# A change to a kernel

A Trainium2 kernel in raw Bass. Each change is traced through the code before it is run; then its result is given, and at the end why.

## The inputs

From the reference program:

~~~python
D_MODEL = 2048
BATCH = 1
SEQ = 256
DEPTH = 1
DEC_BATCH = 8
DEC_SEQ = 1
PAST_LEN = 2048
PAGE_SIZE = 128
A_GROUPS = 8
A_GROUP_DIM = D_MODEL // 16
A_WIDTH = A_GROUPS * A_GROUP_DIM
CHUNK = 128
B_HEADS = 8
B_HEAD_K = 128
B_HEAD_V = D_MODEL // 16
B_KW = B_HEADS * B_HEAD_K
B_VW = B_HEADS * B_HEAD_V
HGRN_CHUNK = 64
N_EXPERTS = 16
N_EXPERT_GROUPS = 4
EXPERTS_PER_GROUP = N_EXPERTS // N_EXPERT_GROUPS
TOP_K = 2
D_FF = D_MODEL // 2
ALPHA = (2.0 * DEPTH) ** 0.25
BETA = (8.0 * DEPTH) ** -0.25
LN_EPS = 1e-5
IN_COLS = 2 * A_WIDTH + 2 * B_KW + 2 * B_VW + 2 * D_MODEL
kernel_name = "hybrid_sgu_hgrn2_grouped_moe_deepnorm_step"
_drawn_inputs = setup_inputs
def setup_inputs(seed: int = 0) -> dict:
    key = jax.random.key(seed)
    ks = jax.random.split(key, 24)
    f32 = jnp.float32
    def nrm(k, shape, scale):
        return scale * jax.random.normal(k, shape, f32)
    return {
        "x_prompt": nrm(ks[0], (BATCH, SEQ, D_MODEL), 1.0),
        "x_sample": nrm(ks[1], (DEC_BATCH, DEC_SEQ, D_MODEL), 1.0),
        "state_hgrn": nrm(ks[2], (DEPTH, DEC_BATCH, B_HEADS, B_HEAD_K, B_HEAD_V), 0.5),
        "w_in": nrm(ks[3], (DEPTH, D_MODEL, IN_COLS), D_MODEL ** -0.5),
        "sgu_ln_g": 1.0 + nrm(ks[4], (DEPTH, A_WIDTH), 0.02),
        "sgu_ln_b": nrm(ks[5], (DEPTH, A_WIDTH), 0.02),
        "w_s": nrm(ks[6], (DEPTH, A_GROUPS, CHUNK, CHUNK), CHUNK ** -0.5),
        "b_s": 1.0 + nrm(ks[7], (DEPTH, A_GROUPS, CHUNK), 0.1),
        "lb_logits": nrm(ks[8], (DEPTH, B_KW), 0.5),
        "hgrn_norm_g": 1.0 + nrm(ks[9], (DEPTH, B_VW), 0.02),
        "w_out_a": nrm(ks[10], (DEPTH, A_WIDTH, D_MODEL), BETA * A_WIDTH ** -0.5),
        "w_out_b": nrm(ks[11], (DEPTH, B_VW, D_MODEL), BETA * B_VW ** -0.5),
        "w_o": nrm(ks[12], (DEPTH, D_MODEL, D_MODEL), BETA * D_MODEL ** -0.5),
        "ln1_g": 1.0 + nrm(ks[13], (DEPTH, D_MODEL), 0.02),
        "ln1_b": nrm(ks[14], (DEPTH, D_MODEL), 0.02),
        "router_w": nrm(ks[15], (D_MODEL, N_EXPERTS), D_MODEL ** -0.5),
        "router_b": nrm(ks[16], (N_EXPERTS,), 0.01),
        "w_gate": nrm(ks[17], (DEPTH, N_EXPERTS, D_MODEL, D_FF), D_MODEL ** -0.5),
        "w_up": nrm(ks[18], (DEPTH, N_EXPERTS, D_MODEL, D_FF), D_MODEL ** -0.5),
        "w_down": nrm(ks[19], (DEPTH, N_EXPERTS, D_FF, D_MODEL), BETA * D_FF ** -0.5),
        "ln2_g": 1.0 + nrm(ks[20], (DEPTH, D_MODEL), 0.02),
        "ln2_b": nrm(ks[21], (DEPTH, D_MODEL), 0.02),
    }
def setup_inputs(seed=0):
    import zlib
    import numpy as np
    out = dict(_drawn_inputs(seed))
    spreads = {}
    factors = {'sgu_ln_g': 22.142,
     'sgu_ln_b': 21.312,
     'hgrn_norm_g': 23.339,
     'ln2_g': 23.55,
     'ln2_b': 22.71,
     'router_b': 2.805,
     'b_s': 4.107}
    for name, (base, spread) in spreads.items():
        noise = np.random.default_rng([zlib.crc32(name.encode()), seed]).standard_normal(out[name].shape)
        drawn = base * np.exp(spread * noise) if base else spread * noise
        out[name] = __import__('jax').numpy.asarray(drawn.astype(out[name].dtype))
    for name, factor in factors.items():
        out[name] = (out[name] * factor).astype(out[name].dtype)
    return out
~~~

## The kernel

This version passes the check below. Parts that the changes do not touch are left out, as marked.

~~~python
from contextlib import ExitStack
import numpy as np
import concourse.bass as bass
from concourse import mybir
F32 = mybir.dt.float32
F32R = mybir.dt.float32r
I32 = mybir.dt.int32
ALU = mybir.AluOpType
ACT = mybir.ActivationFunctionType
AX = mybir.AxisListType
P = 128
D = 2048
NP_ = 256
NS = 8
T = NP_ + NS
KD = D // P
H = 8
W = H * P
FF = D // 2
E = 16
EG = 4
G4 = E // EG
CAP = 64
NOV = (2 * T) // CAP
NOVP = NOV // 2
NPAIR = E // 2
NITEM = E + NOV + 2
ALPHA = 2.0 ** 0.25
EPS = 1e-5
SLOT = 4096
FAR = 8192.0
TINY = 1e-30
GROUPS = [("f", 24, 8), ("q", 16, 8), ("i", 32, 8), ("v", 8, 8), ("g", 40, 8), ("u", 0, 8), ("ga", 48, 16), ("gb", 64, 16)]
N_IN = 80
N_OUT = 32
Q_OUT = N_OUT // 2
QUANTA = N_IN + Q_OUT + KD
QW = KD * P
UNITS = 24
W_FREE = 0
ONCE = 10
UNIT_ORDER = [(0, p, q) for p in (0, 1) for q in range(4)] + [(1, 0, 0), (1, 0, 1)] + [(0, 2, q) for q in range(4)] + [(1, p, q) for p in range(3) for q in range(4) if (p, q) not in ((0, 0), (0, 1))]
LEVELS = 8
N_SC = 9
WARM_UP = 15
CUTS = (0, 2, 4, 6, 8, 10, 13, 16)
CHUNKS = len(CUTS) - 1
KEEP_WARM = 20
FIRST = 3
BLK = 32
NEAR = 6
def start_of(name):
    n = 0
    for g, _, k in GROUPS:
        if g == name:
            return n
        n += k
    raise KeyError(name)
TILE_COL = [first + j for _, first, tiles in GROUPS for j in range(tiles)]
def tiles_done(q):
    return q + 1 if q < N_IN else N_IN + 2 * (q - N_IN + 1) if q < N_IN + Q_OUT else q + 1 + Q_OUT
def build(nc, x_t, w_in, ws_t, w00, b_s, lng, lnb, lbl, normg, state, woa, wob, wo, ln1g, ln1b, rw, rb,
          wg, wu, wd, ln2g, ln2b, y, st_p, st_s, v_s):
    with ExitStack() as ctx:
        def sem(name):
            return ctx.enter_context(nc.semaphore(name))
        HT = H * T
        where = [16512]
        def place(name, shape):
            words = int(np.prod(shape[1:]))
            t = nc.alloc_sbuf_tensor_at(name, shape, F32, offset=where[0])
            at_byte = where[0]
            where[0] += (words * 4 + 31) // 32 * 32
            return t, at_byte
        def parts(name, shape, at_byte):
            return nc.alloc_sbuf_tensor_at(name, shape, F32R, offset=at_byte)
        low, low_b = place("ring_low", [P, 4, SLOT])
        low_end, _ = place("low_end", [P, 2 * HT - SLOT])
        high, high_b = place("ring_high", [P, 4, SLOT])
        xt, xt_b = place("xt", [P, KD, T])
        reg_uv, uv_b = place("reg_uv", [P, 3 * HT])
        reg_pk, pk_b = place("reg_pk", [P, 2 * HT])
        reg_qg, qg_b = place("reg_qg", [P, 2 * HT])
        def ring_slot(s):
            return low[:, s, :] if s < 4 else high[:, s - 4, :]
        def by_block(slot):
            return slot.rearrange("p (k n) -> p k n", k=8)
        def slot_of(m):
            return m % 8
        FIRST_SLOT = {0: 3, 2: 4, 3: 5, 4: 6, 5: 7, 6: 0, 8: 1, 1: 2}
        def first_slot(m):
            return FIRST_SLOT[m]
        def refill_slot(m):
            return first_slot(8 if m == ONCE + 7 else m - ONCE)
        def two_slots(s):
            return low[:, s:s + 2, :] if s < 4 else high[:, s - 4:s - 2, :]
        low_words = low[:, :, :].rearrange("p s w -> p (s w)")
        raw_at = [0, QW, 2 * QW, 4 * QW]
        raw_w = [low_words[:, a:a + QW] for a in raw_at]
        w_lo = [parts(f"w_lo{n}", [P, QW], low_b + 4 * a) for n, a in enumerate(raw_at)]
        w_hi = [parts(f"w_hi{n}", [P, QW], at_byte)[:, :] for n, at_byte in enumerate((low_b + 4 * 3 * QW, low_b + 4 * 5 * QW, high_b + 4 * 13312))]
        w_early = [parts(f"w_early{a}", [P, QW], qg_b + 4 * a * HT) for a in range(2)]
        def hi_of(q):
            if FIRST <= q < FIRST + 2:
                return w_early[q - FIRST][:, :]
            return w_hi[q % 3 if q < N_IN + Q_OUT else q % 2]
        raw_early = reg_uv[:, 2 * HT:2 * HT + QW]
        lo_early = parts("lo_early", [P, QW], uv_b + 4 * 2 * HT)
        first_raw = low_words[:, 0:FIRST * QW].rearrange("p (k n) -> p k n", k=KD)
        lo_first = parts("lo_first", [P, FIRST * QW], low_b)[:, :].rearrange("p (k n) -> p k n", k=KD)
        def raw_of(q):
            return raw_early if q == FIRST + 1 else raw_w[q % 4]
        def lo_of(q):
            return lo_early[:, :] if q == FIRST + 1 else w_lo[q % 4][:, :]
        def chunk(buf, c):
            return buf.rearrange("p (k n) -> p k n", k=KD)[:, CUTS[c]:CUTS[c + 1], :]
        def chunk_of(buf, q, c):
            return buf[:, CUTS[c]:CUTS[c + 1], P * q:P * q + P]
        def raw_count(q):
            return q // 4 + (1 if q % 4 >= FIRST else 0)
        x_lo = parts("x_lo", [P, KD, T], low_b + 4 * 3 * SLOT)
        x_hi = parts("x_hi", [P, KD, T], xt_b)
        y_parts = parts("y_parts", [P, 2, 2, H, T], high_b)
        m_hi = parts("m_hi", [P, KD, T], pk_b)
        m_lo = parts("m_lo", [P, KD, T], qg_b)
        def fm(region, at, tiles):
            return region[:, at:at + tiles * T].rearrange("p (k t) -> p k t", t=T)
# ... lines 128 to 153 left out
        v_dram = nc.dram_tensor("sample_v", [H, NS, P], F32, kind="Internal").ap()
# ... lines 155 to 157 left out
        def by_row(rows, tt, c):
            return x1[rows, tt, 1024 * (c // 2):1024 * (c // 2) + 1024].rearrange("t (w p) -> t w p", w=8)[:, :, 64 * (c % 2):64 * (c % 2) + 64]
        def natural(tt, rows, c):
            return by_row(rows, tt, c).rearrange("t w p -> t p w")
        def by_eight(bank):
            return bank.rearrange("t (p w) -> t w p", w=8)
# ... lines 164 to 173 left out
        def by_hidden(bank):
            return bank.rearrange("s (f w) -> s w f", w=4)
# ... lines 176 to 183 left out
        before = reg_qg[:, 2 * D:2 * D + P]
# ... lines 185 to 187 left out
        def take(n):
            a = at[0]
            at[0] += n
            return small[:, a:a + n]
# ... lines 192 to 209 left out
        plan = take(1 + NOV).bitcast(I32)
        own = take(2 * NS).rearrange("p (c b) -> p c b", b=NS)
        group_sum = take(E)
        assert at[0] <= 648, at
# ... lines 214 to 218 left out
        def rtake(n):
            a = rat[0]
            rat[0] += n
            return rt[:, a:a + n]
        def t3(n=E):
            return rtake(3 * n).rearrange("p (a e) -> p a e", a=3)
# ... lines 225 to 236 left out
        more, number, which, wtmp = (rtake(4 * E).rearrange("p (e b) -> p e b", b=4) for _ in range(4))
# ... lines 238 to 245 left out
        def halves(buf, h, side):
            return buf[:, :, 0:NP_].rearrange("p k (b w x) -> p k b w x", w=2, x=h)[:, :, :, side, :]
        def packed(h, side):
            if h < 32:
                return halves(z, h, side)
            return z[:, :, P * side:P * side + P].rearrange("p k (b x) -> p k b x", x=h)
        def total(buf, h, side):
            return halves(buf, h, side)[:, :, :, h - 1:h].broadcast_to([P, H, NP_ // (2 * h), h])
        psum = [ctx.enter_context(nc.psum_tensor(f"bank{b}", [P, 512], F32)) for b in range(8)]
        x_in = [sem(f"x_in{q}") for q in range(CHUNKS - 1)]; side_in = sem("side_in"); par_in = sem("par_in"); ws_ready = sem("ws_ready"); ln1_in = sem("ln1_in"); router_in = sem("router_in")
        landed = [sem(f"landed{s}") for s in range(8)]; both_landed = x_in[1:5]
        w_used = sem("w_used"); once_in = {7: sem("once_in7"), 9: sem("once_in9")}
        x_in.append(once_in[7])
# ... lines 259 to 285 left out
        DIAG_AT, I_TR_AT, V_TR_AT = I0 + 1, (I0 + 5, V0), (V0 + 4, V0 + 8)
        LEVEL_AT = [I0 + 4, V0 + 1, V0 + 5, V0 + 10, V0 + 15, V0 + 18, V0 + 21, V0 + 24]
        KFIN_AT, STATE_AT = GA0 + 2, GA0 + 4
        SAMPLE_AT = STATE_AT + 1
        PROD_AT = SAMPLE_AT + 2
        OUT_AT = PROD_AT + 2
        assert PROD_AT + H <= GB0
        SGU_AT = OUT_AT + H - 1
        NORM_AT = SGU_AT + 4
        SUMS_AT = 8
        Y_AT = NORM_AT + 6
        block = ctx.enter_context(nc.Block())
        @block.sync
        def _(sp):
# ... lines 300 to 302 left out
            def two_units(experts, m):
                a, part, q = UNIT_ORDER[m]
                rows = (FF if part == 2 else D) // 2
                return (wg, wu, wd)[part][experts[a], (q // 2) * rows:(q // 2 + 1) * rows, :].rearrange("(p k) n -> p (k n)", p=P)
            def weights(experts, m):
                at_col = SLOT * (UNIT_ORDER[m][2] % 2)
                return two_units(experts, m)[:, at_col:at_col + SLOT]
            def first_unit(m):
                sp.dma_start(ring_slot(first_slot(m)), weights((0, 1), m)).then_inc(landed[first_slot(m)], 16)
            def once_unit(m):
                sp.dma_start(once[m], weights((0, 1), m)).then_inc(once_in[m], 16)
            for q in range(FIRST, QUANTA):
                if q >= FIRST + 2:
                    sp.wait_ge(gemm, max(FIRST, tiles_done(q - 4)))
                if q < N_IN:
                    col = TILE_COL[q] * P
                    src, kk = w_in[:, col:col + P], KD
                elif q < N_IN + Q_OUT:
                    j = (q - N_IN) // 2
                    src, kk = (woa, wob)[(q - N_IN) % 2][:, 2 * P * j:2 * P * (j + 1)], H
                else:
                    j = q - N_IN - Q_OUT
                    src, kk = wo[:, P * j:P * (j + 1)], KD
                sp.dma_start(raw_of(q).rearrange("p (k n) -> p k n", k=kk),
                             src.rearrange("(k p) n -> p k n", p=P)).then_inc(raw_in[q % 4], 16)
                if q == N_IN + 8:
                    sp.dma_start(xt[:, :, :], x_t.rearrange("(k p) t -> p k t", p=P)).then_inc(x_again_in, 16)
                j = q - N_IN - Q_OUT
                if j >= 4 and j % 2 == 0 and j <= 12:
                    sp.wait_ge(gemm, N_IN + N_OUT)
                    first_unit((0, 2, 3, 4, 5)[j // 2 - 2])
            for done, m in ((KD - 2, 6), (KD - 1, 8), (KD, 1)):
                sp.wait_ge(gemm, N_IN + N_OUT + done)
                first_unit(m)
            sp.wait_ge(raw_mm, 1)
            once_unit(7)
            once_unit(9)
            def expert_pair(i, experts, first=False, last=False):
                for m in range(ONCE, ONCE + 8) if first else ():
                    back = 10 if m < ONCE + 7 else 9
                    s = refill_slot(m)
                    sp.wait_ge(w_used, W_FREE + m - back + 1)
                    sp.dma_start(ring_slot(s), weights(experts, m)).then_inc(landed[s], 16)
                for m in range(ONCE + 8 if first else 0, UNITS - 4 if last else UNITS, 2):
                    s = slot_of(m)
                    sp.wait_ge(w_used, i * UNITS + (W_FREE + m - 6))
                    sp.dma_start(two_slots(s), two_units(experts, m)).then_inc(both_landed[s // 2], 16)
                for m in range(UNITS - 4, UNITS) if last else ():
                    s, q = slot_of(m), m % 4
                    sp.wait_ge(w_used, i * UNITS + (W_FREE + m - 7))
                    src = wd[experts[1], :, 512 * q:512 * q + 512].rearrange("(k p) n -> p k n", p=P)
                    if m < UNITS - 1:
                        sp.dma_start(by_block(ring_slot(s)), src).then_inc(landed[s], 16)
                    else:
                        sp.dma_start(by_block(ring_slot(s))[:, 0:4, :], src[:, 0:4, :]).then_inc(landed[s], 16)
                        sp.dma_start(by_block(ring_slot(s))[:, 4:8, :], src[:, 4:8, :]).then_inc(half_in, 16)
            expert_pair(0, (0, 1), first=True)
            with sp.Fori(1, NPAIR - 1) as i:
                expert_pair(i, (i * 2, i * 2 + 1))
            expert_pair(NPAIR - 1, (E - 2, E - 1), last=True)
            sp.wait_ge(plan_ready, 1)
            pairs = sp.value_load(plan[0:1, 0:1], min_val=0, max_val=NOVP)
            with sp.If(pairs > 0):
                sp.wait_ge(gain_ev, 4)
                sp.wait_ge(xg_ready, 7)
                with sp.Fori(0, pairs) as j:
                    e0 = sp.value_load(plan[0:1, bass.ds(j * 2 + 1, 1)], min_val=0, max_val=E - 1)
                    e1 = sp.value_load(plan[0:1, bass.ds(j * 2 + 2, 1)], min_val=0, max_val=E - 1)
                    expert_pair(j + NPAIR, (e0, e1))
            sp.wait_ge(w_used, pairs * UNITS + ((NPAIR - 1) * UNITS + W_FREE + 20))
            for a, par in enumerate((ln2g, ln2b)):
                for nn in range(4):
                    sp.dma_start(ln2q[32 * nn:32 * nn + 32, a, :], par[512 * nn:512 * nn + 512].partition_broadcast(32)).then_inc(ln2q_in, 16)
            def store(tt, c, made):
                sp.wait_ge(ya_ready if tt else y_ready, made)
                sp.dma_start(y[P * tt:P * tt + P, 512 * c:512 * c + 512], acc[:, tt, 512 * c:512 * c + 512]).then_inc(y_out, 16)
            store(0, 0, 1)
# ... lines 380 to 391 left out
        def _(pool):
            n = [0]
            def link(ins):
                n[0] += 1
                ins.then_inc(pool_chain, 1)
                pool.wait_ge(pool_chain, n[0])
# ... lines 398 to 432 left out
            def load_v(h):
                pool.dma_start(vb[h % 2], v_dram[h].partition_broadcast(P)).then_inc(vb_in[h % 2], 16)
# ... lines 435 to 443 left out
            def load_state(h):
                pool.dma_start(s0b[h % 4], state[:, h].rearrange("b k v -> k b v")).then_inc(s0_in[h % 4], 16)
            for h in range(H):
# ... lines 447 to 459 left out
                if h == 4:
                    pool.wait_ge(v_ln, 3)
                    pool.dma_start(v_s, vtm[0:NS, 2, :]).then_inc(vs_out, 16)
                if 1 <= h and h + 3 < H:
                    pool.wait_ge(s_out[(h - 1) % 4], 16)
                    load_state(h + 3)
# ... lines 466 to 496 left out
        def _(pe):
            def gemm_tile(n, hi, lo, of_hi, of_lo):
# ... lines 499 to 505 left out
                for k in range(kk):
                    if n == N_IN + N_OUT and k % 2 == 0:
                        pe.wait_ge(ml_ready, k // 2 + 1)
                    out = psum[n % 4][:, 0:T]
# ... lines 510 to 513 left out
            def transposes(done, src, batch, evacuated):
                if batch:
                    pe.wait_ge(evacuated, 3)
                for tt in range(2):
                    for j in range(4):
                        mm = pe.transpose(psum[4 + tt][:, P * j:P * (j + 1)], src[:, 4 * batch + j, P * tt:P * tt + P], ident[:, :])
                    mm.then_inc(done, 1)
                for j in range(4):
                    mm = pe.matmul(psum[6][32 * j:32 * j + NS, 0:P], src[:, 4 * batch + j, 2 * P:2 * P + NS], ident[:, :], start=True, stop=True)
                mm.then_inc(done, 1)
# ... lines 524 to 561 left out
            def v_transposes(batch):
                pe.wait_ge(act_evac, V0 + 4 * batch + 4)
                pe.wait_ge(lvl_cp, 4 * (3 if batch == 0 else 4))
                for tt in range(2):
                    for j in range(4):
                        mm = pe.transpose(psum[4 + tt][:, P * j:P * (j + 1)], vi[:, 4 * batch + j, P * tt:P * tt + P], ident[:, :])
                    mm.then_inc(v_tr, 1)
                for j in range(4):
                    mm = pe.matmul(psum[6][32 * j:32 * j + NS, 0:P], vi[:, 4 * batch + j, 2 * P:2 * P + NS], ident[:, :], start=True, stop=True)
                mm.then_inc(v_tr, 1)
# ... lines 572 to 645 left out
            def sample_products(h):
                pe.wait_ge(s_new, h + 1)
                if h >= 2:
                    pe.wait_ge(s_qe, h - 1)
                q_of = fqk.rearrange("p a h b -> p (a h b)")[:, NS * (H + h):NS * (H + h) + 32]
                for j in range(4):
                    mm = pe.matmul(psum[5 + 2 * (h % 2)][32 * j:32 * j + 32, 0:2 * P], q_of, s0b[h % 4][:, 2 * j:2 * j + 2, :], start=True, stop=True)
                mm.then_inc(s_q, 1)
            def sample_out(h):
                pe.wait_ge(s_qe, h + 1)
                for c in range(2):
                    mm = pe.matmul(psum[6][:, NS * h:NS * h + NS], outer[:, P * c:P * c + P], own[:, c, :], start=(c == 0), stop=(c == 1))
                mm.then_inc(s_o, 1)
            def split_of(q, kk):
                pe.wait_ge(lo_ready, q + 1 - FIRST)
                return tuple(w.rearrange("p (k n) -> p k n", k=kk) for w in (hi_of(q), lo_of(q)))
# ... lines 662 to 695 left out
            def raw_logits(batch):
                if batch == 0:
                    pe.wait_ge(sums_ready, 1)
                for g in range(4):
                    k = 4 * batch + g
                    mm = pe.matmul(psum[7][32 * g:32 * g + E, 0:T], rwg[:, k, :], xt[:, k, :], start=(batch == 0), stop=(batch == 3))
                return mm
            def to_tm(batch, js=range(4), done=True):
                for tt in range(3):
                    m = P if tt < 2 else NS
                    if batch:
                        pe.wait_ge(h_ev, 3 * (batch - 1) + tt + 1)
                    for j in js:
                        if tt == 2 and batch < 3:
                            mm = pe.matmul(psum[6][32 * j:32 * j + NS, 0:P], xt[:, 4 * batch + j, 2 * P:2 * P + NS], ident[:, :], start=True, stop=True)
                        else:
                            mm = pe.transpose(psum[4 + tt][0:m, P * j:P * (j + 1)], xt[:, 4 * batch + j, P * tt:P * tt + m], ident[:, :])
                    if done:
                        mm.then_inc(h_tr, 1)
            for j in range(KD):
# ... lines 716 to 720 left out
                gemm_tile(n, [hi[:, k, :] for k in range(KD)], [lo[:, k, :] for k in range(KD)], m_hi, m_lo)
                if j % 4 == 1 and j > 4:
                    pe.wait_ge(dve_evac, N_OUT + j - 1)
                    raw_logits(j // 4 - 1)
# ... lines 725 to 730 left out
            def fill(times, bank=psum[1]):
                for _ in range(times):
                    pe.matmul(bank[:, 0:P], ones[:, :], ones[:, :], start=True, stop=True)
# ... lines 734 to 736 left out
                m = P if tt < 2 else NS
                mm = pe.matmul(psum[0][0:m, E * tt:E * (tt + 1)], lg_fm[:, P * tt:P * tt + m], group_sum, start=True, stop=True)
            mm.then_inc(lg_mm, 1)
            fill(KEEP_WARM)
            pe.wait_ge(sel_ready, 1)
            pe.wait_ge(consts, 2)
            pe.matmul(psum[2][:, 0:3 * E], before[:, :], sel.rearrange("p a e -> p (a e)"), start=True, stop=False)
            for s in range(2):
                mm = pe.matmul(psum[2][:, E * (s + 1):3 * E].rearrange("p (a e) -> p a e", e=E), ones[:, :],
                               sel[:, s:s + 1, :].broadcast_to([P, 2 - s, E]), start=False, stop=(s == 1))
            mm.then_inc(rank_mm, 1)
            for s in range(3):
                mm = pe.matmul(psum[3][:, 0:E], ones[:, :], sel[:, s, :], start=(s == 0), stop=(s == 2))
            mm.then_inc(count_mm, 1)
            fill(2)
            def gather_part(p, r):
                b = psum[7 - r % 2]
                pe.wait_ge(g_ev, p * 4 + (r + 1))
                for j in range(4):
                    for tt in range(3):
                        k = 4 * r + j
                        mm = pe.matmul(b[:, P * j:P * (j + 1)], x1[:, tt, P * k:P * k + P],
                                       pick[:, tt, :, :].rearrange("p a s -> p (a s)"), start=(tt == 0), stop=(tt == 2))
                mm.then_inc(g_mm, 1)
            def gather(p, parts):
                pe.wait_ge(picked, p + 1)
                pe.wait_ge(pick_ev, p)
                for r in parts:
                    gather_part(p, r)
            def unit(i, m, first=False, own=False):
                if first and m in once:
                    pe.wait_ge(once_in[m], 32)
                    return once[m]
                if first and m < ONCE + 8:
                    s = first_slot(m) if m < ONCE else refill_slot(m)
                    pe.wait_ge(landed[s], 16 if m < ONCE else 32)
                    return ring_slot(s)
                s = slot_of(m)
                made = (1 if s >= 2 else 0) + m // 8 + 1 - (1 if own and s >= 4 else 0)
                if first:
                    pe.wait_ge(both_landed[s // 2], 16 * 2)
                else:
                    pe.wait_ge(both_landed[s // 2], i * 48 + (16 * (made + 1) - 48))
                return ring_slot(s)
            def column_unit(m):
                pe.wait_ge(landed[slot_of(m)], 16 * 3)
                return by_block(ring_slot(slot_of(m)))
            def gate_or_up(i, a, part, q, first, own=False):
                wt = unit(i, UNIT_ORDER.index((a, part, q)), first, own).rearrange("p (k n) -> p k n", k=4)
                for kk in range(4):
                    k = 4 * q + kk
                    for half in range(2):
                        mm = pe.matmul(psum[2 * a + part][64 * half:64 * half + 64, :], xg[:, k, CAP * a:CAP * a + CAP],
                                       wt[:, kk, 512 * half:512 * half + 512], start=(k == 0), stop=(k == KD - 1))
                mm.then_inc(w_used, 1)
            def residual(c):
                if c == 0:
                    pe.wait_ge(ln1_in, 16 * 4)
                if c == 1:
                    pe.wait_ge(ob_act, NPAIR * 2 - 1)
                    pe.wait_ge(ob_dve, NPAIR * 2 - 1)
                if c >= 2:
                    pe.wait_ge(res_ev, c - 1)
                for a in range(2):
                    rows = slice(32 * a, 32 * a + KD)
                    for j in range(4):
                        row = 32 * a + 4 * c + j
                        mm = pe.matmul(psum[2 + 2 * (c % 2) + a][:, P * j:P * (j + 1)], ident[rows, row:row + 1].broadcast_to([KD, P]), gain_rows[rows, :],
                                       start=True, stop=True)
                mm.then_inc(res_mm, 1)
            def expert(i, a, gathered=True, last=False, first=False, own=False):
                if gathered and a == 0:
                    pe.wait_ge(g_ev, i * 4 + 6)
                for part in range(2):
                    for q in range(2 if a == 1 and part == 0 else 0, 4):
                        if not gathered and part == 0:
                            if q == 0:
                                pe.wait_ge(x1_ready, 3)
# ... lines 815 to 817 left out
                            pe.wait_ge(g_ev, 3 + q)
                        gate_or_up(i, a, part, q, first, own)
                        if last and a:
                            scatter_first(i, 4 * part + q - 1)
                        if not gathered and part == 0 and q < 2:
                            pe.wait_ge(x1_ready, 12)
                            gather_part(0, q + 2)
                        if last and a == 0 and part == 0:
                            residual(q)
            def pick_transposed(i, first=False, last=False):
                pe.wait_ge(weighted, i + 1)
                if not first:
                    pe.wait_ge(sc_ev, i * N_SC)
                for tt in range(3):
# ... lines 832 to 856 left out
            def hid_transposed(i, a):
                pe.wait_ge(hid_ready, i * 2 + (a + 1))
                for j in range(4):
                    mm = pe.transpose(psum[2 * a][:, P * j:P * (j + 1)], hid[:, P * j:P * (j + 1)], ident[:, :])
                mm.then_inc(hid_tr, 1)
            def down(i, a, gathered_next=True, first=False, own=False):
                if a == 0 and not gathered_next:
                    pe.wait_ge(res_ev, 4)
                pe.wait_ge(hid_ev, i * 2 + (a + 1))
                pe.wait_ge(ob_act, i * 2 + (a + 1))
                pe.wait_ge(ob_dve, i * 2 + (a + 1))
                for q in range(4):
                    wt = unit(i, UNIT_ORDER.index((a, 2, q)), first, own).rearrange("p (k n) -> p k n", k=2)
                    for kk in range(2):
                        k = 2 * q + kk
# ... lines 872 to 875 left out
            def gain_out():
                for c in range(4):
                    rows = slice(32 * c, 32 * c + 2)
                    mm = pe.matmul(psum[c if c < 2 else 4 + c][:, :], ident[rows, 32 * c:32 * c + 1].broadcast_to([2, P]), ln2_rows[rows, :], start=True, stop=True)
                return mm
            def down_last(i):
# ... lines 882 to 893 left out
                for c in range(4):
# ... lines 895 to 898 left out
                    for k in range(8):
                        if c == 3 and k == 4:
                            pe.wait_ge(half_in, 32)
                        for half in range(2):
                            mm = pe.matmul(psum[4 + c % 2][64 * half:64 * half + 64, 0:256], hidt[:, k % 4, k // 4, :],
                                           wt[:, k, 256 * half:256 * half + 256], start=(k == 0), stop=(k == 7))
                        if c and k == 3:
                            scatter_last(i, c - 1)
                    mm.then_inc(w_used, 1)
# ... lines 908 to 930 left out
            def scatter(i):
# ... lines 932 to 938 left out
                for b in range(1, N_SC):
# ... lines 940 to 942 left out
                    pe.matmul(psum[6 + b % 2][:, :], pick_t[:, P * tt:P * tt + P], ob[:, 512 * nn:512 * nn + 512], start=True, stop=True).then_inc(sc_mm, 1)
            def pair(i, first=False, last=False, own=False):
                expert(i, 0, not first, last, first, own)
                if not first and not own:
                    scatter(i - 1)
                if last:
                    pe.wait_ge(res_ev, 4)
                for q in range(2):
                    gate_or_up(i, 1, 0, q, first, own)
                hid_transposed(i, 0)
                pick_transposed(i, first, last)
                down(i, 0, not last, first, own)
                expert(i, 1, last=last, first=first, own=own)
                if last:
                    down_last(i)
                else:
                    gather(i + 1, range(3))
                    hid_transposed(i, 1)
                    gather(i + 1, range(3, 4))
                    down(i, 1, first=first, own=own)
                    if own:
                        scatter(i)
            pe.wait_ge(picked, 1)
# ... lines 966 to 968 left out
            def sample_average(n):
                pe.wait_ge(s_part, n + 1)
                pe.matmul(psum[0][:, n:n + 1], quarter, mv[:, 2, n:n + 1], start=True, stop=True).then_inc(s_avg, 1)
            def norm_bank(tt, c):
                return psum[(0, 1, 2, 4)[c] if tt == 0 else (3, 6, 7, 5)[c]]
            def carried(c, ready):
                pe.wait_ge(xg_ready, ready)
                pe.matmul(norm_bank(1, c)[:, :], ident[:, :], scaled_acc[:, 1, 512 * c:512 * c + 512], start=True, stop=False)
            def shifted(tt, c):
                rows = slice(32 * c, 32 * c + 2)
                pe.matmul(norm_bank(tt, c)[:, :], shift_rows[rows, P * tt:P * tt + P], ln2_rows[rows, :], start=(tt == 0), stop=True).then_inc(rank_two, 1)
            def last_norm(made):
                carried(0, made + 2)
                pe.wait_ge(sc_ev, (NPAIR - 1) * N_SC + 8)
                carried(1, made + 4)
                carried(2, made + 5)
                fill(5)
                pe.wait_ge(shift_ready, 1)
# ... lines 987 to 1003 left out
                sample_average(0)
                carried(3, made + 7)
                sample_average(1)
                shifted(1, 3)
# ... lines 1008 to 1012 left out
            with pe.Else():
                gather(NPAIR, range(4))
                with pe.Fori(0, pairs) as j:
                    pair(j + NPAIR, own=True)
                pe.wait_ge(sc_ev, pairs * N_SC + NPAIR * N_SC)
                gain_out().then_inc(gain_mm, 1)
                last_norm(7)
        @block.scalar
        def _(act):
# ... lines 1022 to 1027 left out
            def hi_part(q):
                if q < QUANTA:
                    if q >= FIRST + 2:
                        ahead = 3 if q < N_IN + Q_OUT + 2 else 2
                        act.wait_ge(gemm, tiles_done(q - ahead))
                    act.wait_ge(raw_in[q % 4], 16 * raw_count(q))
                    act.copy(hi_of(q), raw_of(q)).then_inc(hi_ready, 1)
# ... lines 1035 to 1046 left out
            def exps(lv):
                if lv:
                    act.wait_ge(lvl_mm, 4 * (lv + 1))
                    act.wait_ge(lvl_up, lv)
                else:
                    act.wait_ge(logf, 1)
                    act.wait_ge(zeroed, 1)
                h = 1 << lv
                act.activation(packed(h, 1), halves(pcum, h, 1), ACT.Exp).then_inc(lvl_exp, 1)
                act.activation(packed(h, 0), halves(scum, h, 0), ACT.Exp).then_inc(lvl_exp, 1)
# ... lines 1057 to 1059 left out
            for n in range(N_IN):
# ... lines 1061 to 1066 left out
                else:
                    if name == "v" and j == 0:
                        act.wait_ge(i_tr, 6)
                    if name == "u" and j == 0:
                        act.wait_ge(v_ln, 3)
                    if name == "ga" and j == 0:
                        act.wait_ge(lvl_up, 8)
                    if name == "ga" and j == 8:
                        act.wait_ge(kf_ev, 1)
                    if name == "gb" and j == 0:
                        act.wait_ge(s_new, 8)
                        act.wait_ge(s_out[0], 32)
# ... lines 1079 to 1088 left out
                if n == 1:
                    act.wait_ge(consts, 1)
                    act.wait_ge(lb_sub, 1)
                    act.activation(lbw[:, 1, :], lbw[:, 1, :], ACT.Exp).then_inc(lb_exp, 1)
                if name == "q" and j == 3:
                    act.wait_ge(f_ready, 1)
                    act.activation(pcum[:, :, 0:NP_], pcum[:, :, 0:NP_], ACT.Ln).then_inc(logf, 1)
# ... lines 1096 to 1145 left out
            def pair(i, last=False):
                for a in range(2):
                    act.wait_ge(w_used, i * UNITS + (W_FREE + (8, 20)[a]))
                    if last and a:
                        act.activation(hid, psum[2][:, :], ACT.Silu).then_inc(silu, 1)
                    else:
# ... lines 1152 to 1154 left out
                    if a == 0:
# ... lines 1156 to 1158 left out
                        act.copy(pick_t, psum[7][:, 0:2 * P + 32]).then_inc(pick_ev, 1)
                    if last and a:
                        act.wait_ge(gain_mm, 1)
                        for c in range(4):
                            act.copy(ln2_gain[:, 512 * c:512 * c + 512], psum[c if c < 2 else 4 + c][:, :]).then_inc(gain_ev, 1)
                        act.activation(spare[:, 2:3], eps, ACT.Sqrt)
                        for c in range(4):
                            act.wait_ge(w_used, i * UNITS + (W_FREE + 20 + c + 1))
                            act.copy(ob[0:64, 256 * c:256 * c + 256], psum[4 + c % 2][0:64, 0:256]).then_inc(lob_act if c < 3 else ob_act, 1)
                    else:
                        act.wait_ge(w_used, i * UNITS + (W_FREE + (14, 24)[a]))
                        if last:
                            act.copy(ob[:, 0:512], psum[4][:, :]).then_inc(ob_act, 1)
# ... lines 1172 to 1189 left out
            act.copy(shift_rows[0:98, :], psum[0][0:98, 0:2 * P]).then_inc(shift_ev, 1)
            def scaled(c, made):
                act.wait_ge(rank_two, made)
                act.activation(acc[:, 1, 512 * c:512 * c + 512], psum[(3, 6, 7, 5)[c]][:, :], ACT.Identity, scale=mv[:, 1, 3:4]).then_inc(ya_ready, 1)
            scaled(1, 2)
# ... lines 1195 to 1203 left out
        def _(dve):
            chain = [0]
            def link(ins):
                chain[0] += 1
                ins.then_inc(dve_chain, 1)
                dve.wait_ge(dve_chain, chain[0])
            def lo_to(q_end):
                while lo_next[0] <= min(q_end, QUANTA - 1):
                    q = lo_next[0]
                    dve.wait_ge(hi_ready, q + 1 - FIRST)
                    dve.tensor_tensor(lo_of(q), raw_of(q), hi_of(q).bitcast(F32), ALU.subtract).then_inc(lo_ready, 1)
                    lo_next[0] += 1
# ... lines 1216 to 1230 left out
            for j in range(P // BLK):
                rows = slice(BLK * j, BLK * j + BLK)
                dve.tensor_copy(near_mask[rows, :, :], mask[rows, 0:NEAR, rows])
            link(dve.memset(own, 0.0))
            for c in range(2):
                dve.tensor_copy(own[:, c, c:NS:2], ident[:, c:P:34])
            dve.tensor_reduce(group_sum.unsqueeze(2), ident[:, :].rearrange("p (g e) -> p e g", g=4)[:, 0:E, :], AX.X, ALU.add)
            link(dve.reciprocal(lbw[:, 2, :], lbw[:, 1, :]))
# ... lines 1239 to 1252 left out
            def evac_tm(tr, ev, dst, batch):
                for tt in range(2):
                    dve.wait_ge(tr, 3 * batch + tt + 1)
                    dve.tensor_copy(dst[:, tt, 512 * batch:512 * batch + 512], psum[4 + tt][:, :]).then_inc(ev, 1)
                dve.wait_ge(tr, 3 * batch + 3)
                for j in range(4):
                    at_col = 512 * batch + P * j
                    ins = dve.tensor_copy(dst[0:NS, 2, at_col:at_col + P], psum[6][32 * j:32 * j + NS, 0:P])
                ins.then_inc(ev, 1)
# ... lines 1262 to 1285 left out
            def decay(lv, n):
                h = 1 << lv
                dve.wait_ge(lvl_exp, 2 * lv + 2)
                dve.tensor_tensor(packed(h, 1), packed(h, 1), halves(qf, h, 1), ALU.mult)
                dve.tensor_tensor(packed(h, 0), packed(h, 0), halves(kf, h, 0), ALU.mult).then_inc(lvl_z, 1)
                lo_to(n + 4)
                link(dve.tensor_tensor(halves(scum, h, 0), halves(scum, h, 0), total(pcum, h, 1), ALU.add))
                dve.tensor_tensor(halves(pcum, h, 1), halves(pcum, h, 1), total(pcum, h, 0), ALU.add).then_inc(lvl_up, 1)
                dve.wait_ge(lvl_up, lv + 1)
            def level_done(lv, n):
                lo_to(n + 2)
                copies(lv)
                if lv < 7:
                    lo_to(n + 3)
                    decay(lv + 1, n)
# ... lines 1301 to 1398 left out
            def merged_lo(r):
                dve.wait_ge(mh_ready, r + 1)
                two = slice(2 * r, 2 * r + 2)
                dve.tensor_tensor(m_lo[:, two, :], gb[:, two, :], m_hi[:, two, :].bitcast(F32), ALU.subtract).then_inc(ml_ready, 1)
            lo_to(N_IN + 2)
            dve.wait_ge(act_evac, N_IN)
            for r in range(Q_OUT):
# ... lines 1406 to 1429 left out
                lo_to(min(N_IN + r + 3, N_IN + Q_OUT + 1))
                if r % 2 == 0 and r:
                    merged_lo(r // 2 - 1)
            merged_lo(Q_OUT // 2 - 1)
            def h_tm(batch):
                for tt in range(2):
                    dve.wait_ge(h_tr, 3 * batch + tt + 1)
                    dve.bn_stats(stat[:, tt, batch, :], psum[4 + tt][:, :])
                    dve.tensor_copy(by_row(slice(0, P), tt, batch), by_eight(psum[4 + tt][:, :])).then_inc(h_ev, 1)
                dve.wait_ge(h_tr, 3 * batch + 3)
                rows = by_row(slice(0, NS), 2, batch)
                for j in range(4):
                    ins = dve.tensor_copy(rows[:, :, 16 * j:16 * j + 16], by_eight(psum[6][32 * j:32 * j + NS, 0:P]))
                ins.then_inc(h_ev, 1)
                dve.wait_ge(h_ev, 3 * batch + 3)
                dve.bn_stats(stat[0:NS, 2, batch, :], rows)
            def last_stats(half):
                for tt in range(3):
                    m = P if tt < 2 else NS
                    dve.wait_ge(h_tr, 9 + 3 * half + tt + 1)
                    ins = dve.bn_stats(stat[0:m, tt, 3 + half, :], psum[4 + tt][0:m, 256 * half:256 * half + 256])
                return ins
            for j in range(KD):
# ... lines 1453 to 1460 left out
                lo_to(N_IN + Q_OUT + j + 2)
                if j % 4 == 1 and j > 4:
                    h_tm(j // 4 - 1)
                if j == KD - 2:
# ... lines 1465 to 1488 left out
            def by_group(a):
                return a.rearrange("p a (g e) -> p (a g) e", e=EG)
            def places(out, values, n, beats):
                link(dve.tensor_tensor(beats, values.unsqueeze(2).broadcast_to([P, n, EG, EG]),
                                       values.unsqueeze(3).broadcast_to([P, n, EG, EG]), ALU.subtract))
                flat = beats.rearrange("p g e f -> p g (e f)")
                link(dve.tensor_tensor(flat, flat, order.rearrange("p e f -> p (e f)").unsqueeze(1).broadcast_to([P, n, EG * EG]), ALU.is_gt))
                link(dve.tensor_reduce(out, beats.rearrange("p g e f -> p (g e) f"), AX.X, ALU.add))
# ... lines 1497 to 1512 left out
            def choose(p):
                dve.tensor_tensor(pick[:, :, :, :], iota_far.unsqueeze(1).unsqueeze(1).broadcast_to([P, 3, 2, CAP]),
                                  sel_at[:, :, bass.ds(p * 2, 2)].unsqueeze(3).broadcast_to([P, 3, 2, CAP]), ALU.is_equal).then_inc(picked, 1)
            def take_gathered(p):
                for r in range(4):
                    dve.wait_ge(g_mm, p * 4 + (r + 1))
                    for k in range(4 * r, 4 * r + 4):
                        ins = dve.tensor_scalar(xg[:, k, :], psum[7 - r % 2][:, P * (k % 4):P * (k % 4) + P], gain_fm[:, 0, k:k + 1], gain_fm[:, 1, k:k + 1],
                                                ALU.mult, ALU.add)
                    ins.then_inc(g_ev, 1)
# ... lines 1523 to 1549 left out
            def plan_end():
                link(dve.tensor_reduce(planf[:, 0:1], nmore, AX.X, ALU.add))
                link(dve.tensor_scalar(evens, ecol[:, 0:NOVP], 2.0, None, ALU.mult))
                link(dve.tensor_tensor(evens, planf[:, 0:1].broadcast_to([P, NOVP]), evens, ALU.is_gt))
                link(dve.tensor_reduce(planf[:, 0:1], evens, AX.X, ALU.add))
                dve.tensor_copy(plan, planf).then_inc(plan_ready, 1)
            def weigh(p):
                dve.tensor_tensor(pick[:, :, :, :], pick[:, :, :, :], wt_at[:, :, bass.ds(p * 2, 2)].unsqueeze(3).broadcast_to([P, 3, 2, CAP]),
                                  ALU.mult).then_inc(weighted, 1)
            def out_part(i, c):
                dve.wait_ge(w_used, i * UNITS + (W_FREE + 20 + c + 1))
                dve.tensor_copy(ob[64:128, 256 * c:256 * c + 256], psum[4 + c % 2][64:128, 0:256]).then_inc(lob_dve if c < 3 else ob_dve, 1)
            def result_first(i):
                dve.wait_ge(w_used, i * UNITS + (W_FREE + 14))
                dve.tensor_copy(ob[:, 512:1024], psum[5][:, :]).then_inc(ob_dve, 1)
            def add_first(i):
                dve.wait_ge(early_mm, 2)
                for nn in range(4):
                    rows = slice(32 * nn, 32 * nn + 32)
                    ins = dve.tensor_tensor(acc_s[rows, :], acc_s[rows, :], psum[6 + nn % 2][rows, :], ALU.add)
                ins.then_inc(early_ev, 1)
                for tt in range(2):
                    for nn in range(4):
                        part = acc[:, tt, 512 * nn:512 * nn + 512]
                        dve.wait_ge(early_mm, 2 + 4 * tt + nn + 1)
                        dve.tensor_tensor(part, part, psum[6 + nn % 2][:, :], ALU.add).then_inc(early_ev, 1)
            def add_part(i, c):
                for half in range(2):
                    at_col = 512 * c + 256 * half
                    part = acc[:, :, at_col:at_col + 256]
                    dve.wait_ge(sc_mm, i * N_SC + (2 * c + half + 1))
                    dve.tensor_tensor(part, part, psum[6 + half][:, :].rearrange("p (a n) -> p a n", n=256), ALU.add).then_inc(sc_ev, 1)
            def stats_part(i, tt, c):
                dve.wait_ge(sc_ev, i * N_SC + (2 * c + 2))
                return dve.bn_stats(stat[:, tt, c, :], acc[:, tt, 512 * c:512 * c + 512])
            def gain_part(tt, c):
                cols = slice(512 * c, 512 * c + 512)
                dve.tensor_tensor(scaled_acc[:, tt, cols], acc[:, tt, cols], ln2_gain[:, cols], ALU.mult).then_inc(xg_ready, 1)
            def hidden(i, a, last=False):
                dve.wait_ge(silu, i * 2 + (a + 1))
                if last:
                    dve.tensor_tensor(hid, hid, psum[3][:, :], ALU.mult).then_inc(hid_ready, 1)
                    return
                dve.tensor_tensor(hid_out, hid_out, by_hidden(psum[2 * a + 1][:, :]), ALU.mult).then_inc(hid_ready, 1)
            def result(i, a):
                dve.wait_ge(w_used, i * UNITS + (W_FREE + (14, 24)[a]))
                dve.tensor_copy(ob[64 * a:64 * a + 64, 1024:1536], psum[5][0:64, :])
                dve.tensor_copy(ob[64 * a:64 * a + 64, 1536:2048], psum[5][64:128, :]).then_inc(ob_dve, 1)
            def add_scattered(i):
                dve.wait_ge(sc_mm, i * N_SC + 1)
                dve.tensor_tensor(acc_s, acc_s, psum[6][:, :], ALU.add).then_inc(sc_ev, 1)
                for b in range(1, N_SC):
                    tt, nn = divmod(b - 1, 4)
                    part = acc[:, tt, 512 * nn:512 * nn + 512]
                    dve.wait_ge(sc_mm, i * N_SC + (b + 1))
                    dve.tensor_tensor(part, part, psum[6 + b % 2][:, :], ALU.add).then_inc(sc_ev, 1)
            def choose_next(i):
                dve.wait_ge(pick_tr, i + 1)
                choose(i + 1)
            def residual(c):
# ... lines 1610 to 1623 left out
                link(dve.tensor_tensor(acc_s[quad, :], acc_s[quad, :], part1[quad, 2, :], ALU.add))
            def pair(i, last=False, own=False):
                weigh(i)
                if last:
                    for c in range(4):
                        residual(c)
                hidden(i, 0)
                if not own:
                    add_scattered(i - 1)
                if not last:
                    choose_next(i)
                if last:
# ... lines 1636 to 1667 left out
                else:
                    take_gathered(i + 1)
                    result(i, 1)
                    if own:
                        add_scattered(i)
            weigh(0)
# ... lines 1674 to 1693 left out
            def sample_add():
                dve.wait_ge(sc_mm, NPAIR * N_SC)
                dve.tensor_tensor(acc_s[:, 0:256], acc_s[:, 0:256], psum[4][:, 0:256], ALU.add)
                dve.tensor_tensor(acc_s[:, 256:512], acc_s[:, 256:512], psum[5][:, 0:256], ALU.add).then_inc(sc_ev, 1)
            def scaled(c, made):
                cols = slice(512 * c, 512 * c + 512)
                dve.wait_ge(rank_two, made)
                dve.scalar_tensor_tensor(out=acc[:, 0, cols], in0=scaled_acc[:, 0, cols], scalar=mv[:, 0, 3:4], in1=psum[(0, 1, 2, 4)[c]][:, :],
                                         op0=ALU.mult, op1=ALU.add).then_inc(y_ready, 1)
            def last_norm(own):
                dve.wait_ge(l_std, 2)
                link(dve.reciprocal(mv[:, 0:2, 3], mv[:, 0:2, 2]))
# ... lines 1706 to 1713 left out
                gain_part(0, 3)
                dve.wait_ge(xg_ready, 8 if own else 15)
                scaled(0, 1)
                scaled(1, 6)
# ... lines 1718 to 1756 left out
def kernel(**inputs):
# ... lines 1758 to 1779 left out
    for name, v in f32.items():
        arrays[name] = np.ascontiguousarray(v)
        args.append(nc.dram_tensor(name, arrays[name].shape, F32, kind="ExternalInput").ap())
    for name, shape in (("y", (T, D)), ("st_p", (H, P, P)), ("st_s", (NS, H, P, P)), ("v_rows", (NS, W))):
        args.append(nc.dram_tensor(name, shape, F32, kind="ExternalOutput").ap())
# ... lines 1785 to 1789 left out
~~~

## The check

Each version is built for the chip and then run in the instruction-level simulator with its race detector on. The run must end, and the outputs must be finite and agree with the reference within bounds. A version can fail by a data race, a semaphore race, a deadlock, NaN or inf, wrong values, a read of memory that it has not written, or a refusal by the build. The simulator fills memory that was never written with NaN and refuses most reads of bytes that still belong to an earlier tile.

## Change 1, to the kernel above

~~~diff
--- before.py
+++ after.py
@@ -39,6 +39,7 @@
 UNITS = 24
 W_FREE = 0
 ONCE = 10
+SINGLES = ONCE + 10
 UNIT_ORDER = [(0, p, q) for p in (0, 1) for q in range(4)] + [(1, 0, 0), (1, 0, 1)] + [(0, 2, q) for q in range(4)] + [(1, p, q) for p in range(3) for q in range(4) if (p, q) not in ((0, 0), (0, 1))]
 LEVELS = 8
 N_SC = 9
@@ -91,7 +92,7 @@
         def first_slot(m):
             return FIRST_SLOT[m]
         def refill_slot(m):
-            return first_slot(8 if m == ONCE + 7 else m - ONCE)
+            return slot_of(m) if m > ONCE + 7 else first_slot(8 if m == ONCE + 7 else m - ONCE)
         def two_slots(s):
             return low[:, s:s + 2, :] if s < 4 else high[:, s - 4:s - 2, :]
         low_words = low[:, :, :].rearrange("p s w -> p (s w)")
@@ -338,12 +339,12 @@
             once_unit(7)
             once_unit(9)
             def expert_pair(i, experts, first=False, last=False):
-                for m in range(ONCE, ONCE + 8) if first else ():
-                    back = 10 if m < ONCE + 7 else 9
+                for m in range(ONCE, SINGLES) if first else ():
+                    back = 10 if m < ONCE + 7 else 9 if m < ONCE + 8 else 8
                     s = refill_slot(m)
                     sp.wait_ge(w_used, W_FREE + m - back + 1)
                     sp.dma_start(ring_slot(s), weights(experts, m)).then_inc(landed[s], 16)
-                for m in range(ONCE + 8 if first else 0, UNITS - 4 if last else UNITS, 2):
+                for m in range(SINGLES if first else 0, UNITS - 4 if last else UNITS, 2):
                     s = slot_of(m)
                     sp.wait_ge(w_used, i * UNITS + (W_FREE + m - 6))
                     sp.dma_start(two_slots(s), two_units(experts, m)).then_inc(both_landed[s // 2], 16)
@@ -767,12 +768,12 @@
                 if first and m in once:
                     pe.wait_ge(once_in[m], 32)
                     return once[m]
-                if first and m < ONCE + 8:
+                if first and m < SINGLES:
                     s = first_slot(m) if m < ONCE else refill_slot(m)
-                    pe.wait_ge(landed[s], 16 if m < ONCE else 32)
+                    pe.wait_ge(landed[s], 16 if m < ONCE else 32 if m < ONCE + 8 else 48)
                     return ring_slot(s)
                 s = slot_of(m)
-                made = (1 if s >= 2 else 0) + m // 8 + 1 - (1 if own and s >= 4 else 0)
+                made = (1 if s >= 4 and not own else 0) + m // 8 + 1
                 if first:
                     pe.wait_ge(both_landed[s // 2], 16 * 2)
                 else:
~~~

### Trace

1. The diff, hunk by hunk.
- Constants: adds `SINGLES = ONCE + 10` = 20.
- `refill_slot`: for m > 17 it returns `slot_of(m)` = m % 8. This concerns ring slots 2 and 3 for m = 18 and 19.
- `expert_pair` on the sync queue: with `first`, the single-unit loop runs m = 10..19 instead of 10..17. `back` becomes 10, 9 or 8. Units 18 and 19 now increment `landed[2]` and `landed[3]`. The two-slot loop starts at 20, so the first pair loses one increment of `both_landed[1]`.
- `unit` on the tensor queue: with `first`, m < 20 waits on `landed[s]`, at 48 for m = 18 and 19.
- `made` changes from `(1 if s >= 2 else 0) + m // 8 + 1 - (1 if own and s >= 4 else 0)` to `(1 if s >= 4 and not own else 0) + m // 8 + 1`.

2. The tensor queue's order in the first pair. `expert(i, 0, ...)` runs parts 0 and 1 with q = 0..3, which are units 0..7. `gate_or_up(i, 1, 0, q)` with q = 0, 1 gives units 8 and 9. `down(i, 0, ...)` takes `UNIT_ORDER.index((0, 2, q))` = 10..13. `expert(i, 1)` takes 14..19, and `down(i, 1)` takes 20..23. Each `gate_or_up` ends with `mm.then_inc(w_used, 1)`. The tail of `down` is left out, but its readers wait for `W_FREE + (14, 24)[a]`, so four units of `down` raise the count from 10 to 14. Unit m is therefore finished when `w_used` reaches m + 1.

3. Slot holders. `FIRST_SLOT` gives 0→3, 1→2, 2→4, 3→5, 4→6, 5→7, 6→0, 8→1, with 7 and 9 held in `once`. The refills follow: m=10 → `first_slot(0)` = 3, m=11 → `first_slot(1)` = 2, 12→4, 13→5, 14→6, 15→7, 16→0, and 17 → `first_slot(8)` = 1. Slots 2 and 3 are crossed: slot 3 holds unit 10 and slot 2 holds unit 11.

4. Waits of the unchanged refills. m=10 waits for `w_used` ≥ 10-10+1 = 1 and replaces unit 0, finished at 1. m=11 waits for 2 and replaces unit 1, finished at 2. m=16 waits for 7 (unit 6). m=17 waits for 17-9+1 = 9 (unit 8). These close.

5. Waits of the new refills. Does `back` = 8 name the unit that held the slot?
- m=18: `s` = 18 % 8 = 2, wait 18-8+1 = 11. Slot 2 holds unit 11, which is finished at 12.
- m=19: `s` = 3, wait 12. Slot 3 holds unit 10, finished at 11, so that wait is one later than needed.
The formula assumes unit m-8 was in slot m % 8, that is unit 10 in slot 2. The crossed placement breaks this for m=18. The old code waited for `m - 6` = 12 before filling slots 2 and 3 together, which covered both units.

6. Does anything else hold the copy of unit 18 back until unit 11 has been read? The sync queue's previous waits in `expert_pair` reach at most 9. Its earlier waits in the preload (`gemm`, `raw_mm`) all lie before the expert phase. The wait for m=19 comes after the copy of m=18 is issued. No other wait stands between the two, so `sp.wait_ge(w_used, 11)` is the gate.

7. What the tensor engine does at that moment. `w_used` reaches 11 when unit 10, q = 0 of `down(0, 0)`, completes. The next weights are q = 1: `unit(0, 11, True)` gives `s = refill_slot(11)` = 2, waits for `landed[2]` ≥ 32, and returns `ring_slot(2)`. Its matmuls, `for kk in range(2)` over k = 2 and 3, read `low[:, 2, :]`. Meanwhile `sp.dma_start(ring_slot(2), weights(experts, 18))` writes the same 4096 words of every partition. A DMA engine has no ordering with the tensor queue beyond its semaphore wait, and this wait omits unit 11. The read and the write are unordered: a write after read is exposed in SBUF.

8. Is `landed[2]` itself affected? Unit 1 adds 16, unit 11 brings it to 32, and unit 18 to 48. Unit 11's tensor wait is `landed[2]` ≥ 32. Copy 18 may be issued at `w_used` = 11, before that wait is known to have passed, and nothing on the sync queue waits for copy 11 to land. The Trainium skill's DMA section warns that two DMAs in flight sharing one semaphore can meet a wait through mixed engine increments, before the earlier one has landed. So the wait for 32 can in principle be met with help from copy 18. That is a second face of the same short wait. In the ordinary timing copy 11 was issued at `w_used` = 2, nine units earlier, so its 16 would already be present; the overlap on the bytes comes first.

9. Slot 3's semaphore: units 0, 10 and 19 bring `landed[3]` to 16, 32 and 48. Copy 19 is issued at `w_used` ≥ 12, after unit 10 has been consumed, so its count is clean. Unit 19 waits for 48 and returns slot 3. Unit 18 waits for 48 on `landed[2]` and returns slot 2. The addresses agree with the copies.

10. `made` in later pairs. `both_landed = x_in[1:5]` has a base of 16 from its other use, consistent with the first pair's wait of 32 after one two-slot copy.
- s = 0, pair 1, m = 0: `made` = 1, wait 48 + 32 - 48 = 32. That is base plus one copy.
- s = 2, pair 1, m = 2: `made` = 1, wait 32. The first pair no longer adds here, so base plus one is 32. Previously 48 included the first pair's copy.
- s = 4, m = 4: `made` = 2, wait 48: base, first pair's m=20, then pair 1's m=4.
- A middle case, pair 3, m = 10, s = 2: `made` = 2, wait 144 + 48 - 48 = 144 = 16 + 6·16 + 2·16. It agrees.
- Overflow pairs: the last static pair loads m=20..23 singly, so s ≥ 4 loses one copy and `own` removes it. For s = 2 the last pair still loads m=18 as a pair, so nothing is removed. These close.

11. Two-slot copies after the new singles. m=20 waits for 14 and fills slots 4 and 5, held by units 12 and 13. m=22 waits for 16 and fills slots 6 and 7, held by 14 and 15. Pair 1, m=2 waits for 24-4 = 20 and replaces units 18 and 19. `column_unit` uses only slots 4..7 at 48, whose `landed` counts are untouched. No deadlock appears, since each new wait names a count produced by earlier units whose data is already requested.

12. Weighing. Counts and addresses hold everywhere except the release of slot 2 for unit 18, which is one unit too early. The missing order between that copy and unit 11's matmuls exists on every schedule, and the copy becomes eligible just as unit 11 starts. The race detector is expected to report a data race on ring slot 2. The semaphore overlap on `landed[2]` is the less likely first report, and wrong values would come only after either.

Verdict before the run: it fails with a data race (chance of passing: 4 in 100).

### Result

The version failed with a data race.

~~~text
RaceCondition: Single-core race (core 0)
WRITE(ring_low_49) without proper synchronization with prior op READ(ring_low_49) which is PE instruction #6258, but this WRITE is only synchronized with PE instructions through #6257. The current op is SDMA packets on HWDGE queue of SP (qSPDynamicHW) engines 0,1,2,3,4,5,6,7,8,9,10,11,12,13,14,15 (#135 on engine 0).
Prior Instruction I-7466 :  PE Matmult wait:S[landed2]>=32 out=[dt.float32@bank4_set:[[512, 64], [1, 512]]] in=[dt.float32@ring_low_49_set+8192:[[16384, 128], [1, 512]], dt.float32@xt_52_set+768:[[4224, 128], [1, 64]]] start_tensor_calc=False stop_tensor_calc=False tile_size=(128, 64) tile_position=(0, 0) 
Current Instruction I-339 :  SP DMACopy wait:S[w_used]>=11 out=[dt.float32@ring_low_49_set+8192:[[16384, 128], [1, 4096]]] in=[dt.float32@wu_set+3145728:[[8192, 128], [1, 4096]]] queue=qSPDynamicHW mode=Copy oob_is_err=True cce_op=AluOpType.bypass single_packet=False ant_dge_precooked=True  update:S[landed2]+=16
~~~

## Trying a fix

Step 5 found it: I-339 is unit 18's copy at `w_used` ≥ 11, written over slot 2 (+8192); I-7466, PE #6258, is unit 11's read. Unit m must take unit m-8's slot: correcting `refill_slot` makes `back` = 8 exact; a longer wait would also do.

~~~diff
--- before.py
+++ after.py
@@ -93,5 +93,5 @@
             return FIRST_SLOT[m]
         def refill_slot(m):
-            return slot_of(m) if m > ONCE + 7 else first_slot(8 if m == ONCE + 7 else m - ONCE)
+            return first_slot(m - ONCE - 8 if m > ONCE + 7 else 8 if m == ONCE + 7 else m - ONCE)
         def two_slots(s):
             return low[:, s:s + 2, :] if s < 4 else high[:, s - 4:s - 2, :]
~~~

Unit 18 now enters slot 3 after unit 10 finishes at 11, and unit 19 enters slot 2 after unit 11 finishes at 12. Both sides use `refill_slot`, and `landed[2]` and `landed[3]` still reach 48. Pair 1's copy into both slots waits for 20, covering either placement, and `made` recounts correctly. The remaining risk is a dependence in left-out lines or a fault hidden behind the first race. Chance of passing: 93 in 100.

The patched version passed the check.

The pass confirms that the patch cures the fault: each refill from unit 18 on lands in the slot whose holder its wait covers. It adds no wait, keeps unit 18's copy at `w_used` ≥ 11, and gives up no part of the change. The check ran the patched version whole, so the new `made` count was not tested alone, and the version was not run on a chip.

## Why change 1 failed

A refill must wait until the unit that holds its slot has been read, and the holder follows from the placement table, not from m % 8. The rule comes from the code and the detector's report. Before the change one wait at `m - 6` = 12 guarded slots 2 and 3 together, past both holders. A chip is exposed too: the Trainium skill's DMA page says only the issuing sequencer waits, before dispatch.

The trace in hindsight. The forecast was right. Step 5 decided it, and steps 6 and 7 ruled out another gate and named the reading matmuls. Step 2 rested on the left-out tail of `down`, inferring its increments from the readers' (14, 24); the report's boundary between PE instructions agrees. Step 10 took the base of 16 on `both_landed` from unprinted lines. Step 8's second fault, on `landed[2]`, was not reported. The patched version lacks it: copy 19 now adds to `landed[2]` at `w_used` ≥ 12, after unit 11's wait, and copy 18 adds to `landed[3]` at `w_used` ≥ 11, after unit 10's wait.

To carry over. When a paired refill guarded by one wait is split into single refills, list which unit really sits in each slot, and check that each new wait reaches that unit's completion count. A formula such as m % 8 may not hold where the first fills were placed by a table.
